# A change to a kernel

A Trainium2 kernel in raw Bass. Each change is traced through the code before it is run; then its result is given, and at the end why.

## The inputs

From the reference program:

~~~python
D_MODEL = 1024
BATCH = 1
SEQ = 512
DEPTH = 2
CHUNK = 64
N_META = 16
Q_BLOCK = 128
HEAD_DIM = 64
DIFF_WIDTH = D_MODEL // 2
FOX_WIDTH = D_MODEL - DIFF_WIDTH
DIFF_HEADS = DIFF_WIDTH // (2 * HEAD_DIM)
FOX_HEADS = FOX_WIDTH // HEAD_DIM
ROT_DIM = HEAD_DIM // 4
ROPE_THETA = 500000.0
RMS_EPS = 1e-6
SUBLN_EPS = 1e-5
COL_SIZES = (DIFF_WIDTH, DIFF_WIDTH, DIFF_WIDTH, DIFF_WIDTH,
             FOX_WIDTH, FOX_WIDTH, FOX_WIDTH, FOX_HEADS, FOX_WIDTH)
D_IN = 4 * DIFF_WIDTH + 4 * FOX_WIDTH + FOX_HEADS
DEPTH_2 = 1
MEM_LEN = 256
NSA_HEADS = 8
NSA_KV_HEADS = 2
NSA_GROUP = NSA_HEADS // NSA_KV_HEADS
SB_HEADS = 8
MIX_WIDTH = (NSA_HEADS + SB_HEADS) * HEAD_DIM
CMP_LEN = 32
CMP_STRIDE = 16
CMP_HIDDEN = 256
SEL_BLOCK = 64
SEL_TOPK = 16
WINDOW = 512
ROT_DIM_2 = HEAD_DIM // 4
MEM_HEADS = 4
D_FF = 2816
NORM_EPS = 1e-6
NEG = -1e30
FORCE_SCORE = 1e4
KV_W = NSA_KV_HEADS * HEAD_DIM
IN_COLS = sum(IN_SPLITS)
_drawn_inputs = setup_inputs
def setup_inputs(seed=0):
    out = dict(first_inputs(seed))
    for name, value in second_inputs(seed + 1).items():
        if name != "x":
            out[name + "_2"] = value
    return out
def setup_inputs(seed=0):
    import zlib
    import numpy as np
    out = dict(_drawn_inputs(seed))
    spreads = {}
    factors = {'forget_bias': 3.593,
     'subln_gain': 5.716,
     'nsa_q_norm_2': 8.0,
     'nsa_kc_norm_2': 8.0,
     'nsa_ks_norm_2': 8.0,
     'nsa_kw_norm_2': 8.0,
     'cmp_pos_k_2': 8.0,
     'cmp_pos_v_2': 3.254,
     'mem_x_norm_2': 8.0,
     'mem_kv_norm_2': 8.0,
     'mem_q_norm_2': 8.0,
     'mem_k_norm_2': 8.0,
     'ffn2_norm_2': 3.24}
    for name, (base, spread) in spreads.items():
        noise = np.random.default_rng([zlib.crc32(name.encode()), seed]).standard_normal(out[name].shape)
        drawn = base * np.exp(spread * noise) if base else spread * noise
        out[name] = __import__('jax').numpy.asarray(drawn.astype(out[name].dtype))
    for name, factor in factors.items():
        out[name] = (out[name] * factor).astype(out[name].dtype)
    return out
~~~

## The kernel

This version passes the check below. Parts that the changes do not touch are left out, as marked.

~~~python
import math
from contextlib import ExitStack
import numpy as np
import concourse.bass as bass
from concourse import mybir
F32 = mybir.dt.float32
F32R = mybir.dt.float32r
I32 = mybir.dt.int32
ALU = mybir.AluOpType
ACT = mybir.ActivationFunctionType
AX = mybir.AxisListType
D = 1024
T = 512
M = 16
L = M + T
KT = 8
# ... lines 17 to 20 left out
def chunk_sizes():
# ... lines 22 to 27 left out
    s += [1024] * 2 + [1024, -1024] * 8 + [1024] * 2 + [1056] * 6 + [1024] * 4
    s += [1024] * 8
    s += [1024] * 6 + [1024] * 2
    s += ffn
# ... lines 32 to 38 stand in the diff
    _n += _w
NCONST = _n
NC0 = CONST["mean"][0]
NC1 = CONST["strictT"][0]
PARAM = {}
_n = 0
for _name, _w in [("g_norm0", 8), ("g_norm1", 8), ("g_final", 8), ("g_ffn1", 8), ("g_mix", 8),
                  ("g_memx", 8), ("g_memkv", 8), ("g_ffn2", 8), ("g_sub0", 1), ("g_sub1", 1),
                  ("g_q", 1), ("g_kc", 1), ("g_ks", 1), ("g_kw", 1), ("g_mq", 1), ("g_mk", 1),
                  ("fb0", 8), ("fb1", 8), ("lam0", 2), ("lam1", 2), ("pe_k", 16), ("pe_v", 16),
                  ("w2k", 256), ("w2v", 128)]:
    PARAM[_name] = (_n, _n + _w)
    _n += _w
NPARAM = _n
class Queue:
    def __init__(self, sem):
        self.sem, self.n, self.items = sem, 0, []
    def last(self):
        return (self.sem, self.n) if self.n else None
    def __call__(self, fn, *waits, alone=True, signal=True):
        w = list(waits)
        if alone:
            w.append(self.last())
        if signal:
            self.n += 1
        self.items.append((w, fn, signal))
        return (self.sem, self.n)
    def emit(self, eng):
        seen = {}
        for waits, fn, signal in self.items:
            need = {}
            flat = list(waits)
            while flat:
                t = flat.pop()
                if t is None:
                    continue
                if isinstance(t, list):
# ... lines 76 to 86 left out
class Ring:
    def __init__(self, count):
        self.rel = [[] for _ in range(count)]
        self.held = [False] * count
        self.age = list(range(count))
        self.now = count
    def take(self, n=1):
        spans = [k for k in range(len(self.rel) - n + 1) if not any(self.held[k:k + n])]
        k = min(spans, key=lambda k: max(self.age[k:k + n]))
        for i in range(k, k + n):
            self.held[i] = True
        return k, [t for r in self.rel[k:k + n] for t in r]
    def free(self, k, n, *toks):
        for i in range(k, k + n):
            self.rel[i], self.held[i], self.age[i] = list(toks), False, self.now
        self.now += 1
def program(nc, wstream, xT, memT, pos, const, param, out):
# ... lines 104 to 107 left out
    for s in sizes:
        offs.append(offs[-1] + 128 * s)
    ctx = ExitStack()
    with ctx:
        def sem(name):
            return ctx.enter_context(nc.semaphore(name))
        def sb(name, shape, dt=F32, at=None):
            return (at or ctx).enter_context(nc.sbuf_tensor(name, shape, dt))
# ... lines 116 to 120 left out
        h = sb("h", [128, KT, L])
        xh = sb("xh", [128, KT, L], F32R)
        xl = sb("xl", [128, KT, L], F32R)
        NRAW, NW = 2, 2
        raw = [sb(f"raw{i}", [128, CW]) for i in range(NRAW)]
        wh = [sb(f"wh{i}", [128, CW], F32R) for i in range(NW)]
# ... lines 127 to 135 stand in the diff
        small = sb("small", [128, 256])
        PS = ctx.enter_context(nc.psum_tensor("ps", [128, 8 * 512], F32))
        banks = Ring(8)
        span = {}
        class psum:
            @staticmethod
            def take(n=2):
                k, w = banks.take(n)
                span[k] = n
                return k, PS[:, 512 * k:512 * (k + n)], w
            @staticmethod
            def free(k, *toks):
                banks.free(k, span[k], *toks)
        def C(name, a=None, b=None):
            lo, hi = CONST[name]
            if lo >= NC1:
                return cst2[0][:, lo - NC1:hi - NC1] if a is None else cst2[0][:, lo - NC1 + a:lo - NC1 + b]
            return cst[:, lo - NC0:hi - NC0] if a is None else cst[:, lo - NC0 + a:lo - NC0 + b]
        def P_(name, a=None, b=None):
            lo, hi = PARAM[name]
            return par[:, lo:hi] if a is None else par[:, lo + a:lo + b]
        def load(name, dst, src, *waits):
            s = sem(name)
# ... lines 159 to 167 stand in the diff
        loaded, parts = {}, {}
        at = {"load": 0, "split": 0, "part": 0, "done": 0, "use": 0}
        rawheld = [False] * NRAW
        def load_chunk():
            c = at["load"]
# ... lines 173 to 175 left out
            at["load"] += 1
# ... lines 177 to 182 left out
        def load_ahead():
            while load_chunk():
                pass
        def split_chunk():
            c = at["split"]
            while c < len(sizes) and whole[c]:
                c += 1
            load_ahead()
            if c not in loaded or at["part"] - at["done"] >= NW:
                return False
            at["split"] = c + 1
            r, w, n = c % NRAW, at["part"] % NW, sizes[c]
            at["part"] += 1
            a = act(lambda e: e.activation(wh[w][:, 0:n], raw[r][:, 0:n], ACT.Copy),
                    loaded[c], wfree[w], alone=False)
            b = pool(lambda e: e.tensor_tensor(wl[w][:, 0:n], raw[r][:, 0:n],
                                               wh[w][:, 0:n].bitcast(F32), ALU.subtract),
# ... lines 200 to 205 left out
        def chunk():
            c = at["use"]
            at["use"] += 1
            while split_chunk():
# ... lines 210 to 225 left out
        def mm(out_, lhsT, rhs, start, stop, *waits, signal=False, onto=False):
            return pe(lambda e: e.matmul(out_, lhsT, rhs, start=start, stop=stop, skip_group_check=onto), *waits,
                      alone=False, signal=signal)
        def mm3(out_, ws, xs, start, stop, *waits, signal=False):
            mm(out_, ws[0], xs[0], start, False, *waits)
            mm(out_, ws[0], xs[1], False, False)
            return mm(out_, ws[1], xs[0], False, stop, signal=signal)
        def tr(out_, in_, *waits, signal=False):
            k = in_.shape[0]
            return pe(lambda e: e.transpose(out_, in_, ident[0:k, 0:k]), *waits,
                      alone=False, signal=signal)
        def copy_act(dst, src, *waits, scale=1.0, func=ACT.Copy, alone=True, **kw):
            return act(lambda e: e.activation(dst, src, func, scale=scale, **kw), *waits, alone=alone)
        def tt(q, dst, a, b, op, *waits, alone=True):
            return q(lambda e: e.tensor_tensor(dst, a, b, op), *waits, alone=alone)
        def stt(dst, a, s, b, op0, op1, *waits, alone=True):
            return dve(lambda e: e.scalar_tensor_tensor(dst, a, s, b, op0, op1), *waits, alone=alone)
        def ts(dst, a, s1, s2, op0, op1=ALU.bypass, *waits, q=None, alone=True):
            return (q or dve)(lambda e: e.tensor_scalar(dst, a, s1, s2, op0, op1), *waits, alone=alone)
        def vcopy(dst, src, *waits, alone=True):
            return dve(lambda e: e.tensor_copy(dst, src), *waits, alone=alone)
        def fill(dst, v, *waits, q=None, alone=True):
            return (q or dve)(lambda e: e.memset(dst, v), *waits, alone=alone)
# ... lines 249 to 252 left out
        def scan(dst, ones, src, *waits):
            return dve(lambda e: e.tensor_tensor_scan(dst, ones, src, 0.0, ALU.mult, ALU.subtract), *waits)
# ... lines 255 to 257 left out
        def phase():
            fence[0] = [pe.last(), dve.last(), act.last(), pool.last()]
            return fence[0]
        for k in range(8):
            span[k] = 1
# ... lines 263 to 269 stand in the diff
        rst_free = [None]
        sums = {}
        def square(k, src, *waits):
# ... lines 273 to 276 left out
            if k:
                t = tt(dve, acc, acc, sq, ALU.add, t, sums[k - 1], alone=False)
                s_free[k % 2] = [t]
            sums[k] = t
        def rstd(n, halves):
            acc = scratch[:, 2, 0:n]
            k, ps, w = psum.take(halves)
            o = ps[:, :].rearrange("p (a b) -> p a b", a=halves)[:, :, 0:n // halves]
            for i in range(halves):
                t = mm(o[:, i, :], C("mean"), acc[:, i * (n // halves):(i + 1) * (n // halves)],
                       True, True, w, sums[KT - 1], t_cst, signal=True)
            s_free[2] = [t]
            r = rst[:, 0:n]
            t = copy_act(r.rearrange("p (a b) -> p a b", a=halves), o, t, rst_free[0], func=ACT.Ln, bias=1e-6,
# ... lines 291 to 296 stand in the diff
            a = copy_act(dst_h, src, *waits, alone=False)
            b = tt(pool, dst_l, src, dst_h.bitcast(F32), ALU.subtract, a, *waits, alone=False)
            return a, b
# ... lines 300 to 313 stand in the diff
            halves = 2 if n > 512 else 1
            k_, ps, w = psum.take(halves)
            m = n // halves
            o = ps[:, :].rearrange("p (a b) -> p a b", a=halves)[:, :, 0:m]
            tok = None
            for i in range(halves):
                for k in range(nk):
                    a, b = c0 + i * m, c0 + (i + 1) * m
# ... lines 322 to 324 left out
        def feature(x_toks, n, c0, evac, xt=None):
            c, hh, ll, tw = chunk()
            def wt(part, k):
                return (hh, ll)[part][:, 128 * k:128 * k + 128]
            k_, o, tok = tile_feature(wt, xt or (xh, xl), x_toks, n, c0, tw)
# ... lines 330 to 332 left out
            if steps is not None:
                next(steps)
                pending.append(steps)
# ... lines 336 to 338 left out
        def token_tiles(x_toks, starts, ncols, evac, xt=None, between=None):
            xt = xt or (xh, xl)
            slots = [psum.take() for _ in range((len(starts) + 1) // 2)]
            toks = []
            for half in range(2):
                c, hh, ll, tw = chunk()
                for i, a in enumerate(starts):
# ... lines 346 to 352 left out
                    toks.append(tok)
                chunk_done(c, tok)
                advance()
                if between is not None:
                    between()
            for i in range(len(starts)):
                k_, ps, w = slots[i // 2]
                t = evac(i, ps[:, 512 * (i % 2):512 * (i % 2) + ncols], toks[len(starts) + i])
                if i % 2:
                    psum.free(k_, prev, t)
# ... lines 363 to 369 stand in the diff
            i = xb_k[0]
            halves = 2 if n > 512 else 1
            k_, ps, w = psum.take(halves)
            m = n // halves
            o = ps[:, :].rearrange("p (a b) -> p a b", a=halves)[:, :, 0:m]
            for j in range(halves):
                t = mm(o[:, j, :], C("rot"), src[:, j * m:(j + 1) * m], True, True, w, t_src, signal=True)
            a = tt(dve, t1b[:, 0, 0:n], src, cos, ALU.mult, t_src, *waits)
            v = t1b[:, 1, 0:n]
            b = tt(dve, v.rearrange("p (a b) -> p a b", a=halves), o,
                   sin.rearrange("p (a b) -> p a b", a=halves), ALU.mult, t)
            psum.free(k_, b)
            for (p0, p1), dst in dsts:
                c = tt(dve, dst, t1b[p0:p1, 0, 0:n], t1b[p0:p1, 1, 0:n], ALU.add)
# ... lines 384 to 394 left out
        osb, fin = tmpn, xb
        fin_free, osb_free = xb_free, tmp_free
        flip = [0]
        bufs = {}
        def attention_buffers(name, scope, start):
            bufs["P"] = sb("Pb" + name, [128, NP, L], at=scope)
            bufs["T"] = [sb(f"PT{name}{i}", [128, 640], at=scope) for i in range(NT)]
            bufs["Tr"] = Ring(NT)
            for k in range(NP):
                Pfree[k] = list(start)
            for k in range(NT):
                bufs["Tr"].free(k, 1, *start)
        def scores(q_lhsT, k_rhs, nkeys, meta, extra, mask, t_in):
            o0 = 112 if meta else 0
            n = nkeys
            k_, ps, w = psum.take(2 if o0 + n > 512 else 1)
            first = min(n, 512 - o0)
            spans = [(0, first)] + ([(first, n)] if n > first else [])
            for a, b in spans:
# ... lines 414 to 416 left out
                if extra is not None:
                    terms += [(extra[0], r, o) for r in extra[1](a, b)]
                if mask is not None and lastpart:
                    mw = mask.shape[1]
                    terms.append((identR[:, :], mask, ps[:, o0 + n - mw:o0 + n]))
                for i, (l_, r_, o_) in enumerate(terms):
                    t = mm(o_, l_, r_, i == 0, i == len(terms) - 1, w, t_in, t_cst, t_ident,
                           signal=(lastpart and i == len(terms) - 1))
            return k_, ps[:, o0:o0 + n], t
        def row_max(k_, S, t):
            c = nmk[0]
            nmk[0] = (c + 1) % 8
            return c, reduce(nm[:, c:c + 1], S, ALU.max, t, nm_free[c], alone=False, negate=True)
        def row_exp(k_, S, c, t_max, rs_ap, *waits):
            p = Pk[0]
            Pk[0] = (p + 1) % NP
            a = copy_act(bufs["P"][:, p, 0:S.shape[1]], S, t_max, Pfree[p], *waits, func=ACT.Exp,
# ... lines 434 to 437 left out
        def flip_pe(p, t, cols, src=None):
            k_, ps, w = psum.take((len(cols) + 3) // 4)
            src = bufs["P"][:, p, :] if src is None else src
            for j, (a, b) in enumerate(cols):
                t2 = tr(ps[0:b - a, 128 * j:128 * j + 128], src[:, a:b], w, t, t_ident, signal=(j == len(cols) - 1))
            if p is not None:
                Pfree[p] = [t2]
            return k_, ps, t2, 128 * len(cols)
        def flip_copy(k_, ps, t2, n, q):
            i, w2 = bufs["Tr"].take()
            buf = bufs["T"][i]
            if q is dve:
                t3 = vcopy(buf[:, 0:n], ps[:, 0:n], t2, w2, alone=False)
            else:
                t3 = copy_act(buf[:, 0:n], ps[:, 0:n], t2, w2, alone=False)
            psum.free(k_, t3)
            return i, buf, t3
# ... lines 455 to 461 stand in the diff
                nonlocal nxt
                while nxt < len(units) and nxt <= s + units[nxt]["ahead"]:
                    S[nxt] = units[nxt]["score"]()
                    nxt += 1
            more(-1)
            if 0 in S:
                mx[0] = row_max(*S[0])
            while s < len(units) or flips or pvs or later:
                got = None
                if s < len(units):
                    if s not in S:
                        more(s)
                        mx[s] = row_max(*S[s])
                    k_, S_, _ = S.pop(s)
                    c, t = mx.pop(s)
                    got = row_exp(k_, S_, c, t, units[s]["sum"], *units[s]["sum_waits"]())
                fl = [(f, flip_pe(f["p"], f["t"], f["blocks"])) for due, f in flips if due <= s]
                flips = [(due, f) for due, f in flips if due > s]
                more(s)
                for job, (i, buf, t3) in pvs:
                    tok = job["pv"](buf, t3)
                    flip_free(i, tok)
                    if job["end"] is not None:
                        later.append(job["end"](tok))
                if s + 1 in S:
                    mx[s + 1] = row_max(*S[s + 1])
                if s < len(units) and "start" in units[s]:
                    later.append(units[s]["start"]())
                if got is not None:
# ... lines 491 to 497 stand in the diff
            f = flip[0]
            flip[0] ^= 1
            w_ = 128 * ntile
            d = osb[0:nq, f, 0:w_]
            if scale_bc is not None:
                t = tt(dve, d.rearrange("p (a b) -> p a b", a=heads), o_ap.rearrange("p (a b) -> p a b", a=heads),
                       scale_bc, ALU.mult, t_o, osb_free[f])
# ... lines 505 to 510 left out
            k_, ps, w = psum.take(1)
            for j in range(ntile):
                t2 = tr(ps[:, 128 * j:128 * j + nq], d[:, 128 * j:128 * j + 128], w, t, signal=(j == ntile - 1))
            if d is not o_ap:
# ... lines 515 to 519 left out
            if gate is None:
                t3 = vcopy(g, src, t2, fin_free[f])
            elif gain is None:
                t3 = tt(dve, g, src, gate, ALU.mult, t2, fin_free[f], *waits)
            else:
                for j in range(ntile):
                    t3 = stt(g[:, j, :], src[:, j, :], gain, gate[:, j, :], ALU.mult, ALU.mult, t2, fin_free[f], *waits,
                             alone=(j == 0))
            psum.free(k_, t3)
            a, b = split(xh[:, dst_t0:dst_t0 + ntile, col0:col0 + nq], xl[:, dst_t0:dst_t0 + ntile, col0:col0 + nq],
                         g, t3, *waits)
            fin_free[f] = [a, b]
            toks += [a, b]
        rs_free = [None, None]
        oa_free = [None]
        def drain(gen):
# ... lines 536 to 561 stand in the diff
        QB = sb("QB", [128, 8, L], at=one)
        KA = sb("KA", [128, 4, L], at=one)
        KB = sb("KB", [128, 4, L], at=one)
        VA = sb("VA", [128, 5, T], at=one)
# ... lines 566 to 572 stand in the diff
            a = 64 * (1 - k % 2)
# ... lines 574 to 580 stand in the diff
        starts = [0] + [M + 128 * i for i in range(4)]
        def evac_copy(dst, src, k_, tok, *waits, scale=1.0, q=None):
            t = copy_act(dst, src, tok, *waits, scale=scale, alone=False) if q is None else \
                vcopy(dst, src, tok, *waits, alone=False)
            psum.free(k_, t)
            return t
        for l in range(2):
            full = l == 0
            n_q, c_q = (L, 0) if full else (T, M)
# ... lines 590 to 593 left out
            x_toks = norm(f"g_norm{l}", h, 0, L, 2, xh, xl, ph)
            halves_q = 2 if full else 1
            def roped(dsts, cos_cols, n, scale):
                def evac(k_, o, tok):
                    i = xb_k[0]
                    xb_k[0] ^= 1
                    x_ = xb[:, i, 0:n]
                    hv = 2 if n > 512 else 1
                    t = copy_act(three(x_, n, hv), o, tok, xb_free[i], scale=scale, alone=False)
                    psum.free(k_, t)
                    yield True
                    a, b, c = rope(x_, t, n, C("cos", *cos_cols), C("sin", *cos_cols), dsts, ph, t_cst)
                    xb_free[i] = [a, b]
# ... lines 607 to 616 left out
            def fq_evac(c):
                def evac(k_, o, tok):
                    for j, ((p0, p1), dst) in enumerate(q_dsts(QB, c, cols)):
                        t = copy_act(three(dst, n_q, halves_q), o[p0:p1, :, :], tok, ph, t_b1, scale=0.125, alone=False)
                    psum.free(k_, t)
                return evac
            def fk_evac(c):
                def evac(k_, o, tok):
                    evac_copy(three(KB[:, c, :], L, 2), o, k_, tok, ph, q=dve)
# ... lines 626 to 628 left out
                feature(x_toks, n_q, c_q, fq_evac(c))
            for c in range(4):
                feature(x_toks, L, 0, roped([((0, 128), KA[:, c, :])], (0, L), L, 1.0))
                feature(x_toks, L, 0, fk_evac(c))
# ... lines 633 to 638 stand in the diff
                t2 = tt(dve, LF[0:rows, 0, 8 * i:8 * i + 8], ps[0:rows, 256:264], P_(f"fb{l}")[0:rows], ALU.add,
                        tok, ph, t_par)
                return [t, t2]
            token_tiles(x_toks, starts, 264, last_v)
            z_, a_, b_ = LF[:, 0, :], LF[:, 1, :], LF[:, 2, :]
            t = stt(a_, z_, -1.0, z_, ALU.mult, ALU.max)
            t = copy_act(a_, a_, t, func=ACT.Exp, scale=-1.0)
            t = copy_act(a_, a_, t, func=ACT.Ln, bias=1.0)
            t = stt(b_, z_, 0.0, a_, ALU.min, ALU.subtract, t)
            k_, ps, w = psum.take()
            tr(ps[0:8, 112:128], LF[0:16, 2, 0:8], w, t, t_ident)
            for i in range(4):
                t = tr(ps[0:8, 128 * (i + 1):128 * (i + 2)], LF[:, 2, 8 * i + 8:8 * i + 16], signal=(i == 3))
            fill(onesr, 1.0, Pfree[0])
            ncm = bufs["P"][0:8, 1, :]
# ... lines 654 to 660 stand in the diff
                    t = copy_act(three(G[:, c, cols[0]:cols[1]], n_q, halves_q), o, tok, ph,
                                 func=ACT.Silu, alone=False)
                    psum.free(k_, t)
                return evac
# ... lines 665 to 667 left out
            att = phase()
# ... lines 669 to 671 left out
            def head_end(l, kind, i, ok, O, nq, c0, par_, t_pv, att):
                def used(t):
                    psum.free(ok, t)
                gate = G[:, 0:4, c0:c0 + nq] if kind == "diff" else G[:, 4:8, c0:c0 + nq]
                if kind == "diff":
                    f = flip[0]
                    sq = osb[0:nq, f, 0:512]
                    ms = small[0:nq, 48:52]
                    t = copy_act(sq, O, t_pv, osb_free[f], func=ACT.Square, alone=False)
                    yield True
                    t = reduce(ms, sq.rearrange("p (a b) -> p a b", a=4), ALU.add, t, alone=False)
                    t = copy_act(ms, ms, t, func=ACT.Ln, scale=1.0 / 128, bias=1e-5, alone=False)
                    t = copy_act(ms, ms, t, func=ACT.Exp, scale=-0.5, alone=False)
                    yield True
                    g = finish_tile(O, t, nq, 4, ms.unsqueeze(2).to_broadcast([nq, 4, 128]), False, 4, 0, c0, gate,
                                    gsub[l], ao_toks, used, att)
                elif i < 0:
                    g = finish_tile(O, t_pv, nq, 8, None, True, 4, 4, c0, gate, None, ao_toks, used, att)
                else:
                    recip(rr[:, par_, 0:8], rs[:, par_, 0:8], t_pv, alone=False)
                    rs_free[par_] = dve.last()
                    g = finish_tile(O, t_pv, nq, 8, rr[:, par_, 0:8].unsqueeze(2).to_broadcast([128, 8, 64]), False,
                                    4, 4, c0, gate, None, ao_toks, used, att)
# ... lines 695 to 697 left out
            def unit(l, kind, i, m, index, Q, K, V, c0, att, t_nc):
                par_ = (i + 1) % 2
                n = M + 128 * (i + 1)
                blocks = [(0, M)] + [(M + 128 * j, M + 128 * j + 128) for j in range(i + 1)]
                nh, hd = (4, 128) if kind == "diff" else (8, 64)
# ... lines 703 to 709 stand in the diff
                    def pv(buf, t3):
                        if hh == 0:
                            outs[(kind, i)] = psum.take(1)
                        ok, ops, ow = outs[(kind, i)]
                        for j, (a, b) in enumerate(blocks):
                            tv = mm(ops[:, hd * hh:hd * hh + hd], buf[0:b - a, 128 * j:128 * j + 128],
# ... lines 716 to 719 left out
                def end(tok):
                    ok, ops, ow = outs[(kind, i)]
                    return head_end(l, kind, i, ok, ops[:, 0:512], 128, c0, par_, tok, att)
                def job(p, t):
                    if kind == "fox":
                        return dict(p=p, t=t, blocks=blocks, pv=pv_of(m), end=end if m == 7 else None)
                    pair.append((p, t))
                    if m % 2 == 0:
                        return None
                    (p0, ta), (p1, tb) = pair
                    del pair[:]
                    q0, q1 = rr[:, par_, m - 1:m], rr[:, par_, m:m + 1]
# ... lines 732 to 738 stand in the diff
                    return dict(p=p0, t=t, blocks=blocks, pv=pv_of(m // 2), end=end if m == 7 else None, lag=2)
                return dict(ahead=1 if i == 3 else 2, score=score, sum=rs[:, par_, m:m + 1],
                            sum_waits=lambda: [rs_free[par_]], job=job)
            for kind in ("diff", "fox"):
                Q, K, V = (QA, KA, VA) if kind == "diff" else (QB, KB, VB)
                nh, hd, t0 = (4, 128, 0) if kind == "diff" else (8, 64, 4)
                tiles = ([-1] if full else []) + [0, 1, 2, 3]
                for i in tiles:
                    par_ = (i + 1) % 2
                    nq = 16 if i < 0 else 128
                    c0 = 0 if i < 0 else M + 128 * i
                    if i < 0:
                        ok, ops, ow = psum.take(1)
                        O = ops[0:16, 0:512]
                        sk, sps, sw = psum.take(1)
                        for m in range(8):
                            o = sps[0:16, 16 * m:16 * m + 16]
                            if kind == "diff":
# ... lines 757 to 765 stand in the diff
                        Pk[0] = (p + 1) % NP
                        Pv = bufs["P"][0:16, p, 0:128]
                        P3 = Pv.rearrange("p (a b) -> p a b", a=8)
                        mx = small[0:16, 32:40]
                        t = reduce(mx, S3, ALU.max, t)
                        t = tt(dve, P3, S3, mx.unsqueeze(2).to_broadcast([16, 8, 16]), ALU.subtract, t, Pfree[p])
                        psum.free(sk, t)
                        t = copy_act(Pv, Pv, t, func=ACT.Exp)
                        t = reduce(mx, P3, ALU.add, t)
                        t = recip(mx, mx)
                        t = tt(dve, P3, P3, mx.unsqueeze(2).to_broadcast([16, 8, 16]), ALU.mult)
# ... lines 777 to 783 stand in the diff
                            t2 = tr(tps[0:16, 16 * hh:16 * hh + 16], bufs["P"][0:16, p, a:a + 16], tw, t,
                                    signal=hh == nh - 1)
                        Pfree[p] = [t2]
                        pi, w2 = bufs["Tr"].take()
                        buf = bufs["T"][pi]
                        t3 = vcopy(buf[0:16, 0:16 * nh], tps[0:16, 0:16 * nh], t2, w2)
                        psum.free(tk, t3)
                        for hh in range(nh):
                            t_pv = mm(ops[0:16, hd * hh:hd * hh + hd], buf[0:16, 16 * hh:16 * hh + 16],
                                      V[0:16, 0, hd * hh:hd * hh + hd], True, True, ow, t3, signal=True)
                        flip_free(pi, t_pv)
                        drain(head_end(l, kind, i, ok, O, 16, c0, None, t_pv, att))
                        continue
                    units += [unit(l, kind, i, m, n_units + m, Q, K, V, c0, att, t_nc) for m in range(8)]
                    n_units += 8
            attention(units)
            ao = list(ao_toks)
            def res_evac(c, scale=None):
                def evac(k_, o, tok):
                    hv = o.shape[1]
                    dst = three(h[:, c, cols[0]:cols[1]], n_q, hv)
                    t = tt(dve, dst, dst, o, ALU.add, tok, alone=False)
# ... lines 806 to 810 left out
        one.close()
        ph = phase()
        r, t_r = rstd(T, 1)
        for k in range(KT):
            t = stt(h[:, k, M:L], h[:, k, M:L], P_("g_final", k, k + 1), r, ALU.mult, ALU.mult, t_r, alone=False)
            square(k, h[:, k, M:L], t)
        rst_free[0] = t
        def ffn(gain, ph, again=False, extra=None):
# ... lines 819 to 823 left out
            for f in range(FT):
                k_, ps, w = psum.take()
                for s in range(2):
                    c, hh, ll, tw = chunk()
                    for k in range(KT):
                        a = 128 * k
                        t = mm3(ps[:, 512 * s:512 * s + 512], (hh[:, a:a + 128], ll[:, a:a + 128]),
                                (xh[:, k, M:L], xl[:, k, M:L]), k == 0, k == KT - 1, w, tw, x_toks[k],
# ... lines 832 to 836 left out
                a = copy_act(xb[:, i, 0:T], ps[:, 0:512], tg, xb_free[i], func=ACT.Silu, alone=False)
                b = tt(dve, tmpn[:, i, 0:T], xb[:, i, 0:T], ps[:, 512:1024], ALU.mult, a, t, tmp_free[i], alone=False)
                psum.free(k_, b)
                xb_free[i] = b
                p, q = split(aH[:, f, :], aL[:, f, :], tmpn[:, i, 0:T], b, ph)
                tmp_free[i] = [p, q]
                act_toks.append([p, q])
# ... lines 844 to 863 left out
        ph = phase()
# ... lines 865 to 904 left out
        QN = sb("QN", [128, 8, T], at=nsa)
# ... lines 906 to 908 left out
        KC = sb("KC", [128, 32], at=nsa)
# ... lines 910 to 916 left out
        ph = phase()
        t_c2 = load("d_cst2", cst2[0][:, :], const[:, NC1:NCONST], ph)
# ... lines 919 to 927 left out
        def head_norm(src, sq_src, t_src, n, gain, dst, *waits):
# ... lines 929 to 935 left out
            t = stt(dst, src, gain, s, ALU.mult, ALU.mult, t, *waits)
# ... lines 937 to 1020 left out
        def gate_exp(br, i, ps, tok):
            return copy_act(Gt[:, i, 8 * br:8 * br + 8], ps[:, 256:264], tok, ph, func=ACT.Exp, scale=-1.0, alone=False)
# ... lines 1023 to 1029 left out
        def compressed_keys():
            ce = small[:, 64:192].rearrange("p (c h n) -> p c h n", c=2, h=2)
            fill(small[:, 64:192], 0.0)
# ... lines 1033 to 1037 left out
            k_, ps, w = psum.take(1)
            for mt in range(2):
                t = mm(ps[:, 0:64], P_("w2k", 128 * mt, 128 * mt + 128), hid[:, 0, mt, :], mt == 0, mt == 1, w, t_hid,
# ... lines 1041 to 1044 left out
            k_, ps, w = psum.take(1)
            for g in range(2):
                for mt in range(2):
                    t2 = mm(ps[0:32, 64 * g:64 * g + 64], hid[:, 1, mt, 32 * g:32 * g + 32],
                            P_("w2v", 64 * mt, 64 * mt + 64), mt == 0, mt == 1, w, t_hid, signal=True)
# ... lines 1050 to 1056 left out
            k_, ps, w = psum.take(1)
            t3 = mm(ps[:, 0:64], C("blk"), sq, True, True, w, t3, signal=True)
            t3 = copy_act(sq, ps[:, 0:64], t3, func=ACT.Ln, bias=1e-6, alone=False)
            psum.free(k_, t3)
            t3 = copy_act(sq, sq, t3, func=ACT.Exp, scale=-0.5)
            t = stt(x_, x_, P_("g_kc"), sq, ALU.mult, ALU.mult, t3)
            yield
            a, b, c = rope(x_, t, 64, small[:, 64:128], small[:, 128:192],
                           [((0, 64), kcx[0:64, 64:128]), ((64, 128), kcx[64:128, 64:128])], t_ce)
            vcopy(KC[0:64, :], kcx[0:64, 64:96], c)
            vcopy(KC[64:128, :], kcx[64:128, 96:128], c, alone=False)
# ... lines 1068 to 1071 left out
        ts(Gt[:, :, :], Gt[:, :, :], 1.0, None, ALU.add, ALU.bypass, act.last())
# ... lines 1073 to 1075 left out
        cmp_.close()
        att = phase()
        attention_buffers("2", nsa, att)
        ao = []
# ... lines 1080 to 1089 stand in the diff
            P3 = Pv.rearrange("p (a b) -> p a b", a=8)
            mx = small[:, 32:40]
            reduce(mx, S3, ALU.max, t)
            t = tt(dve, P3, S3, mx.unsqueeze(2).to_broadcast([128, 8, 32]), ALU.subtract, cfree[0])
            psum.free(sk, t)
            t = copy_act(Pv, Pv, t, func=ACT.Exp)
            yield True
            tt(dve, P3, P3, C("cmp01", 32 * i, 32 * i + 32).unsqueeze(1).to_broadcast([128, 8, 32]), ALU.mult, t)
            reduce(mx, P3, ALU.add)
            ts(mx, mx, 1e-30, None, ALU.max)
            recip(mx, mx)
            tt(dve, mx, mx, Gt[:, i, 0:8], ALU.mult)
            t = tt(dve, P3, P3, mx.unsqueeze(2).to_broadcast([128, 8, 32]), ALU.mult)
# ... lines 1103 to 1105 left out
            buf = scratch[:, 1, 0:256]
            t3 = copy_act(buf, r[1][:, 0:256], r[2], cfree[1], alone=False)
            psum.free(r[0], t3)
            yield True
            ok, ops, ow = psum.take(1)
            for m in range(8):
                tv = mm(ops[:, 64 * m:64 * m + 64], buf[:, 128 * (m // 4):128 * (m // 4) + 128], VC[:, m, :],
# ... lines 1113 to 1121 left out
        def nsa_unit(i, br, m):
            c0 = 128 * i
            n = 128 * (i + 1)
            blocks = [(128 * j, 128 * j + 128) for j in range(i + 1)]
            def score():
                return scores(QN[:, m, c0:c0 + 128], lambda a, b: KSW[:, br, a:b], n, False, None, causalR, [att])
            def pv(buf, t3):
                if m == 0:
                    nsa_out[(i, br)] = psum.take(1)
                ok, ops, ow = nsa_out[(i, br)]
                a = 128 * br + 64 * (m % 2)
                for j in range(i + 1):
                    tv = mm(ops[:, 64 * m:64 * m + 64], buf[:, 128 * j:128 * j + 128], VSW[:, j, a:a + 64],
                            j == 0, j == i, ow, t3, signal=(j == i))
                return tv
            def end(tok):
# ... lines 1138 to 1140 left out
                rs_free[br] = ts(rs[:, br, 0:8], rs[:, br, 0:8], 1e-30, None, ALU.max, ALU.bypass, tok)
                rs_free[br] = recip(r, rs[:, br, 0:8])
                tt(dve, r, r, Gt[:, i, 8 * (br + 1):8 * (br + 1) + 8], ALU.mult)
                u = scratch[:, 2, 0:512]
                t = tt(dve, u.rearrange("p (a b) -> p a b", a=8), ops[:, 0:512].rearrange("p (a b) -> p a b", a=8),
                       r.unsqueeze(2).to_broadcast([128, 8, 64]), ALU.mult, tok)
                psum.free(ok, t)
                t = tt(dve, oa, oa, u, ALU.add, oa_tok[0])
# ... lines 1149 to 1159 left out
        att = phase()
# ... lines 1161 to 1260 left out
        ph = phase()
# ... lines 1262 to 1278 left out
        att = phase()
        ao = []
        mem_out = {}
        def mem_unit(i, m):
            c0 = 128 * i
            def score():
                return scores(QM[:, m, c0:c0 + 128], lambda a, b: KM[:, m // 2, a:b], 256, False, None, None, [att])
            def pv(buf, t3):
# ... lines 1287 to 1289 left out
                for j in range(2):
                    tv = mm(ops[:, 64 * m:64 * m + 64], buf[:, 128 * j:128 * j + 128], VM[:, j, 64 * m:64 * m + 64],
                            j == 0, j == 1, ow, t3, signal=(j == 1))
                return tv
            def end(tok):
# ... lines 1295 to 1297 left out
                yield from finish_tile(ops[:, 0:256], tok, 128, 4, r.unsqueeze(2).to_broadcast([128, 4, 64]), False, 2, 0,
                                       M + c0, None, None, ao, lambda t: psum.free(ok, t), att)
# ... lines 1300 to 1303 left out
        for half in range(2):
            c, hh, ll, tw = chunk()
            for mm_i in range(4):
                m = 4 * half + mm_i
                def wt(part, k, m=mm_i, hh=hh, ll=ll):
                    return (hh, ll)[part][:, 512 * k + 128 * m:512 * k + 128 * m + 128]
                k_, o, tok = tile_feature(wt, (xh, xl), [ao] * 2, T, M, tw, nk=2)
                t = tt(dve, h[:, m, M:L], h[:, m, M:L], o[:, 0, :], ALU.add, tok, alone=False)
                psum.free(k_, t)
                square(m, h[:, m, M:L], t)
# ... lines 1314 to 1317 left out
        sync(lambda e: e.dma_start(out, h[:, :, M:L]).then_inc(s_out, 16), dve.last(), alone=False, signal=False)
# ... lines 1319 to 1336 left out
def constants():
    c = np.zeros((128, NCONST), np.float32)
    def put(name, v):
        c[:, CONST[name][0]:CONST[name][1]] = v
    i = np.arange(128)
    put("ident", np.eye(128))
    put("mean", 1.0 / D)
    put("blk", (i[:, None] // 64 == i[None, :] // 64) / 64.0)
    rot = np.zeros((128, 128))
    for b in (0, 64):
        for d in range(8):
            rot[b + d + 8, b + d] = -1.0
            rot[b + d, b + d + 8] = 1.0
    put("rot", rot)
# ... lines 1351 to 1356 stand in the diff
    q = i[:, None, None] + 128 * np.arange(4)[None, :, None]
    seen = (16 * n[None, None, :] + 31 <= q) & (n[None, None, :] < 31)
    put("cmpadd", np.where(seen, 0.0, NEG).reshape(128, 128))
    put("cmp01", np.where(seen, 1.0, 0.0).reshape(128, 128))
    d = i % 64
    theta = np.float32(500000.0)
    f8 = theta ** (-np.arange(0, 16, 2, dtype=np.float32) / np.float32(16))
    put("freq", np.where(d < 16, f8[d % 8], 0.0)[:, None])
    inv = (np.float32(1.0) / (theta ** (np.arange(0, 16, 2, dtype=np.float32) / np.float32(16)))).astype(np.float32)
    ang = np.where(d < 16, inv[d % 8], 0.0).astype(np.float32)[:, None] * np.arange(L, dtype=np.float32)[None, :]
    put("cos", np.cos(ang.astype(np.float64)))
    put("sin", np.sin(ang.astype(np.float64)))
# ... lines 1369 to 1377 left out
def pieces_of(w, sizes):
    at, out = 0, []
    for n in sizes:
        out.append(w[:, at:at + n])
        at += n
    return out
def weights(a):
    out = []
    for l in range(2):
# ... lines 1387 to 1391 left out
        out += by_halves(fv[:, 0:256]) + by_halves(np.concatenate([fv[:, 256:512], ff], axis=1))
        out += by_cols(dg) + by_cols(fg)
        out += by_cols(a["w_out"][l])
    def ffn(wg, wu, wd):
# ... lines 1396 to 1399 left out
        for m in range(8):
            for f0, f1 in ((0, 8), (8, 16), (16, 22)):
                r.append(d[:, f0:f1, 128 * m:128 * m + 128].reshape(-1))
# ... lines 1403 to 1449 left out
    return np.concatenate([parts[n] for n in PARAM], axis=1)
def kernel(**inputs):
# ... lines 1452 to 1465 left out
    args = [nc.dram_tensor(k, v.shape, mybir.dt.from_np(v.dtype), kind="ExternalInput").ap() for k, v in arrays.items()]
    args.append(nc.dram_tensor("out", (128, KT, T), F32, kind="ExternalOutput").ap())
# ... lines 1468 to 1471 left out
~~~

## The check

Each version is built for the chip and then run in the instruction-level simulator with its race detector on. The run must end, and the outputs must be finite and agree with the reference within bounds. A version can fail by a data race, a semaphore race, a deadlock, NaN or inf, wrong values, a read of memory that it has not written, or a refusal by the build. The simulator fills memory that was never written with NaN and refuses most reads of bytes that still belong to an earlier tile.

## Change 1, to the kernel above

~~~diff
--- before.py
+++ after.py
@@ -32,7 +32,7 @@
     return s
 CONST = {}
 _n = 0
-for _name, _w in [("ident", 128), ("causal", 128), ("chunk", 64),
+for _name, _w in [("ident", 128), ("causal", 128), ("chunk", 64), ("pick", 8),
                   ("mean", 128), ("blk", 128), ("rot", 128), ("freq", 1), ("cos", L), ("sin", L),
                   ("strictT", 128), ("tri", 128), ("negone", 128), ("cmpadd", 128), ("cmp01", 128)]:
     CONST[_name] = (_n, _n + _w)
@@ -127,9 +127,9 @@
         wl = [sb(f"wl{i}", [128, CW], F32R) for i in range(NW)]
         cst = sb("cst", [128, NC1 - NC0])
         identR = sb("identR", [128, 128], F32R)
-        maskR = sb("maskR", [128, 192], F32R)
+        maskR = sb("maskR", [128, 200], F32R)
         ident = identR[:, :].bitcast(F32)
-        causalR, chunkR = maskR[:, 0:128], maskR[:, 128:192]
+        causalR, chunkR, pickR = maskR[:, 0:128], maskR[:, 128:192], maskR[:, 192:200]
         xb = sb("xb", [128, 2, L])
         cst2 = [None]
         par = sb("par", [128, NPARAM])
@@ -159,9 +159,9 @@
             sync(lambda e: e.dma_start(dst, src).then_inc(s, 16), *waits, alone=False, signal=False)
             return (s, 16)
         t_x = [load(f"d_x{i}", h[:, 2 * i:2 * i + 2, :], xT[:, 2 * i:2 * i + 2, :]) for i in range(4)]
-        t_par = load("d_par", par[:, :], param)
         t_mats = load("d_mats", xb[:, 0, 0:NC0], const[:, 0:NC0])
         t_cst = load("d_cst", cst[:, :], const[:, NC0:NC1])
+        t_par = load("d_par", par[:, :], param)
         rawsem = [sem(f"d_raw{i}") for i in range(NRAW)]
         rawfree = [[] for _ in range(NRAW)]
         wfree = [[] for _ in range(NW)]
@@ -263,7 +263,7 @@
             psum.free(k, fill(PS[:, 512 * k:512 * k + 512], 0.0, alone=False))
         table(LN_EXP)
         copy_act(identR[:, :], xb[:, 0, 0:128], t_mats)
-        t_ident = copy_act(maskR[:, :], xb[:, 0, 128:320])
+        t_ident = copy_act(maskR[:, :], xb[:, 0, 128:328])
         scratch = sb("scratch", [128, 4, L])
         s_free = [[] for _ in range(4)]
         rst = sb("rst", [128, L])
@@ -291,6 +291,7 @@
                          alone=False)
             psum.free(k, t)
             return r, copy_act(r, r, t, func=ACT.Exp, scale=-0.5, alone=False)
+        xb_free = [t_ident, None]
         tmpn = sb("tmpn", [128, 2, L])
         tmp_free = [None, None]
         def split(dst_h, dst_l, src, *waits):
@@ -300,14 +301,26 @@
         def norm(gain, src, c0, n, halves, dst_h, dst_l, *waits):
             r, t_r = rstd(n, halves)
             toks = []
-            t = None
+            t = later = None
             for k in range(KT):
-                u = tmpn[:, k % 2, 0:n]
+                buf, free = ((tmpn, tmp_free), (xb, xb_free))[k % 4 // 2]
+                u, i = buf[:, k % 2, 0:n], k % 2
                 t = stt(u, src[:, k, c0:c0 + n], P_(gain, k, k + 1), r, ALU.mult, ALU.mult,
-                        t_r, tmp_free[k % 2], t_par, *waits, alone=False)
-                a, b = split(dst_h[:, k, c0:c0 + n], dst_l[:, k, c0:c0 + n], u, t, *waits)
-                tmp_free[k % 2] = [a, b]
-                toks.append([a, b])
+                        t_r, free[i], t_par, *waits, alone=False)
+                dh, dl = dst_h[:, k, c0:c0 + n], dst_l[:, k, c0:c0 + n]
+                if later is not None:
+                    toks[later[0]].append(tt(dve, *later[1:], alone=False))
+                    free_at = later_free
+                    free_at[0][free_at[1]] = toks[later[0]]
+                    later = None
+                a = copy_act(dh, u, t, *waits, alone=False)
+                if k % 3 == 1:
+                    later, later_free = (k, dl, u, dh.bitcast(F32), ALU.subtract, a, *waits), (free, i)
+                    toks.append([a])
+                else:
+                    b = tt(pool, dl, u, dh.bitcast(F32), ALU.subtract, a, *waits, alone=False)
+                    free[i] = [a, b]
+                    toks.append([a, b])
             rst_free[0] = t
             return toks
         def tile_feature(wt, xt, x_toks, n, c0, tw, nk=KT, cols=None):
@@ -363,7 +376,6 @@
                 elif i == len(starts) - 1:
                     psum.free(k_, t)
                 prev = t
-        xb_free = [t_ident, None]
         xb_k = [0]
         t1b = scratch
         def rope(src, t_src, n, cos, sin, dsts, *waits):
@@ -455,7 +467,7 @@
         def flip_free(i, tok):
             bufs["Tr"].free(i, 1, tok)
         def attention(units):
-            nxt, S, mx = 0, {}, {}
+            nxt, S, mx, turn = 0, {}, {}, 0
             flips, pvs, later = [], [], []
             s = 0
             def more(s):
@@ -491,7 +503,10 @@
                     job = units[s]["job"](*got)
                     if job is not None:
                         flips.append((s + job.get("lag", 1), job))
-                pvs = [(f, flip_copy(*r, dve if s % 2 else act)) for f, r in fl]
+                pvs = []
+                for f, r in fl:
+                    turn = 1 - turn
+                    pvs.append((f, flip_copy(*r, dve if turn else act)))
                 later = [g for g in later if next(g, False)]
                 s += 1
         def finish_tile(o_ap, t_o, nq, heads, scale_bc, copy, ntile, dst_t0, col0, gate, gain, toks, used, *waits):
@@ -536,26 +551,26 @@
             for _ in gen:
                 pass
         lam_init = [0.8 - 0.6 * math.exp(-0.3 * l) for l in range(2)]
-        neglam = [None, None]
-        t_lam = None
+        neglam = [small[:, 8 * l + 5:8 * l + 6] for l in range(2)]
+        gsub = [small[:, 8 * l + 6:8 * l + 7] for l in range(2)]
         fill(small[:, 0:64], 0.0)
-        t_small = dve.last()
-        for l in range(2):
-            b = 8 * l
-            tt(dve, small[0:64, b:b + 1], P_(f"lam{l}", 0, 1)[0:64], P_(f"lam{l}", 1, 2)[0:64], ALU.mult, t_par)
-            t = tt(dve, small[64:128, b + 1:b + 2], P_(f"lam{l}", 0, 1)[64:128], P_(f"lam{l}", 1, 2)[64:128], ALU.mult)
-            k_, ps, w = psum.take()
-            t = mm(ps[:, 0:2], C("mean"), small[:, b:b + 2], True, True, w, t, t_cst, signal=True)
-            t = copy_act(small[:, b + 2:b + 4], ps[:, 0:2], t, scale=1024.0, func=ACT.Exp)
-            psum.free(k_, t)
-            t = tt(dve, small[:, b + 4:b + 5], small[:, b + 3:b + 4], small[:, b + 2:b + 3], ALU.subtract, t)
-            t_lam = ts(small[:, b + 5:b + 6], small[:, b + 4:b + 5], -lam_init[l], None, ALU.add)
-            ts(small[:, b + 6:b + 7], P_(f"g_sub{l}"), 1.0 - lam_init[l], None, ALU.mult)
-            neglam[l] = small[:, b + 5:b + 6]
-        gsub = [small[:, 6:7], small[:, 14:15]]
+        t_lam = [None]
+        def lambdas():
+            for l in range(2):
+                b = 8 * l
+                tt(dve, small[0:64, b:b + 1], P_(f"lam{l}", 0, 1)[0:64], P_(f"lam{l}", 1, 2)[0:64], ALU.mult, t_par)
+                t = tt(dve, small[64:128, b + 1:b + 2], P_(f"lam{l}", 0, 1)[64:128], P_(f"lam{l}", 1, 2)[64:128],
+                       ALU.mult)
+                k_, ps, w = psum.take(1)
+                t = mm(ps[:, 0:2], C("mean"), small[:, b:b + 2], True, True, w, t, t_cst, signal=True)
+                t = copy_act(small[:, b + 2:b + 4], ps[:, 0:2], t, scale=1024.0, func=ACT.Exp)
+                psum.free(k_, t)
+                t = tt(dve, small[:, b + 4:b + 5], small[:, b + 3:b + 4], small[:, b + 2:b + 3], ALU.subtract, t)
+                ts(neglam[l], small[:, b + 4:b + 5], -lam_init[l], None, ALU.add)
+                ts(gsub[l], P_(f"g_sub{l}"), 1.0 - lam_init[l], None, ALU.mult)
+            ts(gq8, P_("g_q"), 0.125, None, ALU.mult)
+            t_lam[0] = ts(gmq8, P_("g_mq"), 0.125, None, ALU.mult)
         gq8, gmq8 = small[:, 16:17], small[:, 17:18]
-        ts(gq8, P_("g_q"), 0.125, None, ALU.mult)
-        t_prep = ts(gmq8, P_("g_mq"), 0.125, None, ALU.mult)
         one = ExitStack()
         attention_buffers("1", one, [])
         QA = sb("QA", [128, 8, L], at=one)
@@ -566,7 +581,6 @@
         VB = sb("VB", [128, 5, T], at=one)
         G = sb("G", [128, 8, L], at=one)
         NCh = sb("NCh", [128, L], F32R, at=one)
-        NCl = sb("NCl", [128, L], F32R, at=one)
         LF = sb("LF", [128, 3, 40], at=one)
         onesr = bufs["P"][0:8, 0, :]
         for k in range(8):
@@ -574,7 +588,6 @@
             fill(QA[a:a + 64, k, :], 0.0, q=pool, alone=False)
             fill(QB[a:a + 64, k, :], 0.0, q=pool, alone=False)
         fill(NCh[:, :].bitcast(F32), 0.0, q=pool)
-        fill(NCl[:, :].bitcast(F32), 0.0, q=pool)
         t_b1 = fill(LF[:, :, :], 0.0, q=pool)
         def q_dsts(Q, tile, cols):
             return [((0, 64), Q[0:64, 2 * tile, cols[0]:cols[1]]), ((64, 128), Q[64:128, 2 * tile + 1, cols[0]:cols[1]])]
@@ -633,6 +646,8 @@
             for c in range(2):
                 token_tiles(x_toks, starts, 256, v_evac(VA, c))
             token_tiles(x_toks, starts, 256, v_evac(VB, 0))
+            if full:
+                lambdas()
             def last_v(i, ps, tok):
                 rows = 16 if i == 0 else 128
                 t = vcopy(VB[0:rows, i, 256:512], ps[0:rows, 0:256], tok, ph, alone=False)
@@ -654,7 +669,8 @@
             t = scan(ncm, onesr, ps[0:8, 112:640], t, Pfree[1])
             psum.free(k_, t)
             Pfree[0] = [t]
-            t_nc = list(split(NCh[0:8, :], NCl[0:8, :], ncm, t, ph, t_b1))
+            t = copy_act(NCh[0:8, :], ncm, t, ph, t_b1)
+            t_nc = tt(dve, NCh[32:40, :], ncm, NCh[0:8, :].bitcast(F32), ALU.subtract, t)
             Pfree[1] = t_nc
             def gate_evac(c):
                 def evac(k_, o, tok):
@@ -703,7 +719,7 @@
                 def score():
                     ex = None
                     if kind == "fox":
-                        ex = (identR[:, m:m + 1].to_broadcast([128, 128]), lambda a, b: (NCh[:, a:b], NCl[:, a:b]))
+                        ex = (pickR[:, m:m + 1].to_broadcast([128, 128]), lambda a, b: (NCh[:, a:b],))
                     return scores(Q[:, m, c0:c0 + 128], lambda a, b: K[:, m // 2, a:b], n, True, ex,
                                   causalR if kind == "fox" else chunkR, [att, t_nc])
                 def pv_of(hh):
@@ -732,7 +748,7 @@
                     P = bufs["P"]
                     t = recip(rr[:, par_, m - 1:m + 1], rs[:, par_, m - 1:m + 1], ta, tb)
                     rs_free[par_] = t
-                    t = tt(dve, q1, q1, neglam[l], ALU.mult, t_lam)
+                    t = tt(dve, q1, q1, neglam[l], ALU.mult, t_lam[0])
                     t = ts(P[:, p1, 0:n], P[:, p1, 0:n], q1, None, ALU.mult)
                     t = stt(P[:, p0, 0:n], P[:, p0, 0:n], q0, P[:, p1, 0:n], ALU.mult, ALU.add)
                     Pfree[p1] = [t]
@@ -757,9 +773,8 @@
                                 t = mm(o, Q[:, m, 0:16], K[:, m // 2, 0:16], True, True, sw, att, signal=m == 7)
                             else:
                                 mm(o, Q[:, m, 0:16], K[:, m // 2, 0:16], True, False, sw, att)
-                                for part in (NCh, NCl):
-                                    mm(o, ident[:, m:m + 1].to_broadcast([128, 16]), part[:, 0:16].bitcast(F32),
-                                       False, False, t_nc)
+                                mm(o, pickR[:, m:m + 1].bitcast(F32).to_broadcast([128, 16]),
+                                   NCh[:, 0:16].bitcast(F32), False, False, t_nc)
                                 t = mm(o, ident[:, 0:16], causalR[:, 0:16].bitcast(F32), False, True, signal=m == 7)
                         S3 = sps[0:16, 0:128].rearrange("p (a b) -> p a b", a=8)
                         p = Pk[0]
@@ -777,7 +792,7 @@
                         if kind == "diff":
                             P4 = Pv.rearrange("p (a m b) -> p a m b", a=4, m=2)
                             t = stt(P4[:, :, 0, :], P4[:, :, 1, :], neglam[l][0:16], P4[:, :, 0, :], ALU.mult, ALU.add,
-                                    t_lam)
+                                    t_lam[0])
                         tk, tps, tw = psum.take(1)
                         for hh in range(nh):
                             a = 16 * (2 * hh if kind == "diff" else hh)
@@ -1080,10 +1095,10 @@
         def compressed(i):
             oa, c0 = OA[:, i % 2, :], 128 * i
             sk, sps, sw = psum.take(1)
+            mm(sps[:, 0:256], ident, C("cmpadd", 32 * i, 32 * i + 32).unsqueeze(1).to_broadcast([128, 8, 32]),
+               True, False, sw, att, t_c2)
             for m in range(8):
-                o = sps[:, 32 * m:32 * m + 32]
-                mm(o, QN[:, m, c0:c0 + 128], KC[:, :], True, False, sw, att, t_c2)
-                t = mm(o, ident, C("cmpadd", 32 * i, 32 * i + 32), False, True, signal=(m == 7))
+                t = mm(sps[:, 32 * m:32 * m + 32], QN[:, m, c0:c0 + 128], KC[:, :], False, m == 7, signal=(m == 7))
             yield True
             S3 = sps[:, 0:256].rearrange("p (a b) -> p a b", a=8)
             Pv = scratch[:, 0, 0:256]
@@ -1351,6 +1366,7 @@
     put("causal", np.where(i[None, :] > i[:, None], NEG, 0.0))
     put("strictT", np.where(i[:, None] >= i[None, :], NEG, 0.0))
     put("chunk", np.where((i[None, 64:] >= 64) & (i[:, None] < 64), NEG, 0.0))
+    put("pick", (i[:, None] == np.arange(8)) | (i[:, None] == 32 + np.arange(8)))
     put("tri", np.where(i[:, None] >= i[None, :], -1.0, 0.0))
     put("negone", -1.0)
     n = np.arange(32)
~~~

### Trace

1. The hunks in order.
 - CONST gains "pick", 8 wide, before "mean".
 - `maskR` grows to 200 columns, with `pickR` at 192:200.
 - The `t_par` load moves after two other loads.
 - The `maskR` copy reads `xb[:, 0, 128:328]`.
 - `xb_free` is defined earlier.
 - `norm` rotates through `tmpn` and `xb`, and defers some low-part subtractions onto dve.
 - The old `xb_free` line goes.
 - `attention` alternates the flip copies by `turn`.
 - The lambda block becomes `lambdas()`, and `neglam`, `gsub`, `t_lam` change form.
 - `NCl` and its fill go.
 - `lambdas()` is called after VB's first half when `full`.
 - `NCh[32:40]` now holds the low part.
 - The fox bias uses `pickR` in `unit` and in the meta tile.
 - `t_lam[0]` is used in two places.
 - `compressed` puts one 256-column mask matmul first.
 - `put("pick", ...)` is added.

2. Constants. The widths before "mean" are 128+128+64+8 = 328, so NC0 = 328. The load writes `xb[:, 0, 0:328]`, and `xb` rows hold L = 528. The `maskR` copy takes 128:328, which is 200 columns, equal to the new width. "pick" sits at 320:328, hence `maskR` 192:200, which is `pickR`. The array `(128, 8)` of booleans broadcasts to ones at rows m and 32+m. `cst` is indexed by `lo - NC0`, so "mean" still starts at 0. Closed.

3. Parameter load order. Each load makes its own semaphore with target 16, so the order on the queue changes no wait. The `norm` scalar operand waits on `t_par`. Closed.

4. `norm`, buffers. The choice is `k % 4 // 2`: k = 0,1 take `tmpn[0]`, `tmpn[1]`; k = 2,3 take `xb[0]`, `xb[1]`; k = 4,5 `tmpn` again; k = 6,7 `xb` again. Does k = 2 overwrite the constants in `xb[0]`? `xb_free = [t_ident, None]`, and `stt` waits on `free[i]`, so the write follows both ACT copies (`t_ident` is the later one, issued with the default `alone=True`, so it also waits for the first). Closed by `free[i]`.

5. `norm`, deferral, trip by trip with KT = 8.
 - k = 0: stt, ACT copy, pool subtract. `toks = [[a,b]]`.
 - k = 1: `1 % 3 == 1`, so `later = (1, xl[:,1], tmpn[1], ...)` and `toks[1] = [a]`. No subtract is issued.
 - k = 2: stt into `xb[0]`, then `later is not None`. The subtract is issued on dve, its token is appended to `toks[1]`, and `tmp_free[1] = toks[1]`. Then pool handles k = 2.
 - k = 3: pool.
 - k = 4: `4 % 3 == 1`, deferred, using `tmpn[0]`.
 - k = 5: stt writes `tmpn[1]` after waiting on `tmp_free[1]`, which contains both readers of k = 1. Then the k = 4 subtract is issued.
 - k = 6: pool, `xb[0]`.
 - k = 7: nothing is pending on entry. `7 % 3 == 1`, so `later = (7, xl[:, 7, ...], xb[1], ...)` and `toks.append([a])`.
 The loop ends there.

6. Is the k = 7 subtract issued after the loop? The lines that follow are `rst_free[0] = t` and `return toks`. The only issue site, `toks[later[0]].append(tt(dve, *later[1:], alone=False))`, lies inside the loop, and `later` is a local that the next call resets to None. So no instruction writes `dst_l[:, 7, c0:c0 + n]`.

7. Who else could have written those bytes before they are read? The first call is `norm(f"g_norm{l}", h, 0, L, 2, xh, xl, ph)` at l = 0. `xl = sb("xl", [128, KT, L], F32R)` is allocated once on the outer scope. The printed writers of `xl` are `norm` and the `split` in `finish_tile`, and the latter runs in the attention after the projections. No printed fill covers `xl`; the fills at the start are of the PSUM banks, `small`, QA, QB, NCh and LF.

8. Who reads them? `feature(x_toks, n_q, c_q, ...)` goes through `tile_feature` with `xt or (xh, xl)` over `range(nk)`, nk = KT = 8. `mm3` issues `mm(out_, ws[0], xs[1], False, False)`, with `xs[1]` a slice of `xl`. At k = 7 this streams `xl[:, 7, ...]`. The token list holds only the ACT copy of `xh[:, 7]`, so nothing blocks the matmul. The body of the inner loop is left out, but `token_tiles` uses the same pair. The first layer's first projections therefore read 528 columns per partition that no instruction wrote. The fill value is NaN, and fp32 accumulation would carry it into Q, K and V.

9. A correction of scope: the missing subtract also leaves `xb_free[1]` at k = 3's tokens. Does the next `copy_act` into `xb[:, 1]` race with k = 7's reader? That reader is the ACT copy, and the next writer is also on ACT; the Trainium skill states that ScalarE's queue is strict FIFO, and the projection matmul whose token gates the write waits on k = 7's ACT copy. No separate race follows.

10. `attention`: `turn` alternates 1, 0, 1 and picks dve or ACT. Each copy carries `t2, w2`, and `psum.free(k_, t3)` follows. Ownership is unaffected. Closed.

11. `lambdas()`. `neglam` and `gsub` are slices of columns 5, 6, 13, 14, the same columns as before. `gq8` is bound after the def but before the call. `t_lam[0]` is read inside `job` and the meta branch, both traced after the call at l = 0, and l = 1 reuses it. `psum.take(1)` gives 512 columns, and 2 are used. Whether left-out lines name `t_small` or `t_prep` cannot be seen.

12. `NCh[32:40]`. The subtract has two SBUF inputs, `ncm` and `NCh[0:8]`, both starting at partition 0, in one quadrant. That avoids the two-quadrant hazard the Trainium skill's VectorE page describes. The output starts at 32, inside `NCh`'s 128 partitions. The pool fill of `NCh` is ordered by `t_b1` on the ACT copy, which the subtract waits for. Column m of `pickR` has ones at m and 32+m, so one matmul adds high and low. The other rows of `NCh` are zero from the fill. Closed.

13. `compressed`. The first matmul writes 8 × 32 = 256 columns with start True; the eight head matmuls then accumulate with start False. The PSUM page says `first_mm` clears the bits of the whole bank and sets those of the written columns, so each head adds onto the mask. Only m = 7 carries stop, and `last_mm` has no effect on hardware; how the check judges the other seven is not shown. Values are right.

14. Weighing. The dropped k = 7 subtraction is certain on every schedule and is met at the first projection of layer 0, before fox bias, lambdas or `compressed` run. It shows as a read of never-written `xl[:, 7, :]`; the same event would also surface as NaN, but the unwritten read comes first. The forecast is a failure by reading memory that was never written.

Verdict before the run: it reads memory that it has not written, or goes out of bounds (chance of passing: 3 in 100).

### Result

The version read memory that it had not written, or went out of bounds.

~~~text
RuntimeError: Attempt to read data for sbuf tensor xl (id: 8) accessed memory that's uninitialized
~~~

## Trying a fix

Step 6 already found the fault behind the message's `xl` (id: 8): the subtraction deferred at k = 7 is never issued. A repair must issue it on dve before `return toks`, appending its token to `toks[7]` and to the `xb` slot's list. No other printed loop drops deferred work.

~~~diff
--- before.py
+++ after.py
@@ -322,4 +322,7 @@
                     free[i] = [a, b]
                     toks.append([a, b])
+            if later is not None:
+                toks[later[0]].append(tt(dve, *later[1:], alone=False))
+                later_free[0][later_free[1]] = toks[later[0]]
             rst_free[0] = t
             return toks
~~~

The flush writes the last low part after its ACT copy, and both the projections and the next writer of `xb[:, 1]` then wait for it. `t` still names the last reader of `rst`. No space or semaphore is added. The remaining risk is a fault the early stop hid: the broadcast mask matmul in `compressed`, the low part at partition 32, or an unprinted user of `xb`. The printed waits make each unlikely. Chance of passing: 85 in 100.

The patched version passed the check.

The run confirms that the missing flush was the fault and that nothing it hid fails the check; it does not prove `lambdas()`, the `turn` rule or `compressed` one by one, and the patched version was not run on a chip. The patch cures the fault. The k = 7 subtract stays on dve as the change intended (the repair did not have to use dve: pool, with the same waits and tokens, would be correct too), and no wait beyond its real readers and slot reuse is added. No part of the change is given up.

## Why change 1 failed

Here the check refused a read of SBUF, of `xl`, that no instruction had written, as the message shows. Before the change each trip of `norm` issued its own `split` and put both tokens into `toks`, so no low part could be left over. A chip would be harmed too: the k = 7 matmul would use whatever bytes lay in that slice, and after later `norm` calls a stale low part (not run).

The trace in hindsight. The forecast was right by the right cause. Steps 5 and 6 decided it, and steps 7 and 8 tied the missing write to the read; these hold. Step 8 rested partly on the left-out loop body of `tile_feature`, and step 7 on left-out lines holding no write of `xl`; the message bears both out as to an unwritten read of `xl`. Steps 11 and 13 left open whether hidden lines name `t_small` or `t_prep`, and how the check judges the missing stops. The patched version keeps both as the change wrote them and passes, which settles them for the check. The trace named no second fault, and the run of the patched version showed none.

To carry over. When a loop defers an instruction to its next trip, list the trips that defer and check whether the last trip is one of them; if so, look for a flush after the loop that also updates the tokens and the free list.
